# A change to a kernel

A Trainium2 kernel in raw Bass. Each change is traced through the code before it is run; then its result is given, and at the end why.

## The inputs

From the reference program:

~~~python
D_MODEL = 1024
BATCH = 1
SEQ = 512
DEPTH = 1
CHUNK = 64
Q_BLOCK = 128
PLE_DIM = 256
EPS = 1e-6
NEG_INF = -1e30
MLA_HEADS = 8
MLA_Q_RANK = 256
MLA_KV_RANK = 128
MLA_NOPE = 64
MLA_ROPE = 32
MLA_QK = MLA_NOPE + MLA_ROPE
MLA_V = 64
ROPE_THETA = 10000.0
DIFF_HEADS = 4
DIFF_QK = 64
DIFF_V = 2 * DIFF_QK
MIX_WIDTH = MLA_HEADS * MLA_V + DIFF_HEADS * DIFF_V
NUM_BUCKETS = 32
MAX_DISTANCE = 1024
D_FF = 2816
CONV_WIDTH = 3
OFF_Q_LAT = 0
OFF_KV_LAT = OFF_Q_LAT + MLA_Q_RANK
OFF_K_ROPE = OFF_KV_LAT + MLA_KV_RANK
OFF_DIFF_Q = OFF_K_ROPE + MLA_ROPE
OFF_DIFF_K = OFF_DIFF_Q + DIFF_HEADS * 2 * DIFF_QK
OFF_DIFF_V = OFF_DIFF_K + DIFF_HEADS * 2 * DIFF_QK
IN_COLS = OFF_DIFF_V + DIFF_HEADS * DIFF_V
ATT_HEADS = 8
ATT_HEAD_DIM = 128
KV_LATENT = 256
IDX_HEADS = 8
IDX_DIM = 64
TOPK_MAX = 256
ATT_SCALE = ATT_HEAD_DIM ** -0.5
INDEX_SCALE = (IDX_HEADS ** -0.5) * (IDX_DIM ** -0.5)
DN_HEADS = 8
DN_DK = 128
DN_DV = 128
CONV_WIDTH_2 = 4
N_GROUPS = 4
EXPERT_TOPK = 2
def setup_inputs(seed=0):
    out = dict(first_inputs(seed))
    for name, value in second_inputs(seed + 1).items():
        if name != "x":
            out[name + "_2"] = value
    return out
def setup_inputs(seed=0):
    import zlib
    import numpy as np
    out = dict(_drawn_inputs(seed))
    spreads = {}
    factors = {'q_lat_norm_g': 4.518,
     'kv_lat_norm_g': 3.022,
     'mla_q_norm_g': 3.865,
     'mla_k_norm_g': 3.995,
     'lambda_q2': 7.09,
     'conv_b': 4.727,
     'ple_norm_g': 2.765,
     'b_ada_2': 3.912,
     'kv_norm_g_2': 22.82,
     'dn_norm_g_2': 22.091}
    for name, (base, spread) in spreads.items():
        noise = np.random.default_rng([zlib.crc32(name.encode()), seed]).standard_normal(out[name].shape)
        drawn = base * np.exp(spread * noise) if base else spread * noise
        out[name] = jnp.asarray(drawn.astype(out[name].dtype))
    for name, factor in factors.items():
        out[name] = (out[name] * factor).astype(out[name].dtype)
    return out
~~~

## The kernel

This version passes the check below. Parts that the changes do not touch are left out, as marked.

~~~python
import math
from collections import Counter
from contextlib import ExitStack
import numpy as np
import concourse.bass as bass
from concourse import mybir
ALU = mybir.AluOpType
ACT = mybir.ActivationFunctionType
AX = mybir.AxisListType
F32 = mybir.dt.float32
I32 = mybir.dt.int32
P = 128
SEQ, D = 512, 1024
NT, KD = SEQ // P, D // P
# ... lines 15 to 26 left out
KV_LAT, IDX_H, IDX_D = 256, 8, 64
# ... lines 28 to 30 left out
EXPERTS, EFF = 32, 512
# ... lines 32 to 38 left out
OFF_Z = OFF_AB + 16
OFF_GATE = OFF_Z + 1024
N_IN2 = OFF_GATE + 2048
# ... lines 42 to 56 stand in the diff
    ("first_inverse", 0, -231), ("A_turned", 0, -90), ("mask", 0, -42), ("turn", 0, 100), ("lower", 0, 122),
    ("update", 0, 181), ("mask", 1, 206), ("lower", 1, 211), ("qk", 0, 220), ("turn", 1, 229),
    ("v_rows", 0, 233), ("mask", 2, 239), ("update", 1, 249), ("turn", 2, 303), ("mask", 3, 318),
# ... lines 60 to 92 left out
def shape_constants():
    c = np.zeros((P, N_CONST), np.float32)
    def put(name, v):
        a, n = CONSTS[name]
        c[:, a:a + n] = np.asarray(v, np.float32).reshape(P, n)
# ... lines 98 to 110 left out
    put("lower", i >= j)
    put("ones", np.ones((P, P)))
    put("iota", np.broadcast_to(j, (P, P)))
# ... lines 114 to 120 stand in the diff
    even = np.arange(P).reshape(32, 2, 2).transpose(2, 1, 0).reshape(2, 64)
    put("level0_even", -1.0 * level(0)[:, even[0]])
    put("ident_even", (i == j)[:, even[0]])
# ... lines 124 to 134 left out
def build(nc, t, out):
# ... lines 136 to 139 left out
    with ExitStack() as ctx:
        def sem(name):
            return ctx.enter_context(nc.semaphore(name))
# ... lines 143 to 145 left out
        def place(at, *dims):
            n = int(np.prod(dims))
            assert at + n <= FREE_FLOATS, (at, dims)
            v = mem[:, at:at + n]
            if len(dims) == 2:
                v = v.rearrange("p (a b) -> p a b", a=dims[0])
            if len(dims) == 3:
                v = v.rearrange("p (a b c) -> p a b c", a=dims[0], b=dims[1])
            return v
# ... lines 155 to 166 left out
        work = top[0]
        def const(name, *dims):
            a, n = CONSTS[name]
            v = cst[:, a:a + n]
            return v.rearrange("p (a b) -> p a b", a=dims[0]) if dims else v
# ... lines 172 to 174 left out
        def rows(name):
# ... lines 176 to 178 left out
        cut = Counter()
# ... lines 180 to 185 left out
        stat8 = tiny(16)
# ... lines 187 to 190 left out
        eps_col, ln_eps_col = tiny(1), tiny(1)
# ... lines 192 to 202 left out
        w_idx = tiny(NT * 8).rearrange("p (a b) -> p a b", a=NT)
# ... lines 204 to 206 left out
        SLOT, SLOTS = 4096, 3
        ring = work
        hT = place(ring + SLOTS * SLOT, KD, SEQ)
        A0 = ring + (SLOTS + 1) * SLOT
        def areas(parts, at=A0):
            o = {}
            for name, dims in parts:
                o[name] = place(at, *dims)
                at += int(np.prod(dims))
            assert at <= FREE_FLOATS, (at, FREE_FLOATS)
            return o
# ... lines 218 to 249 left out
        uvt_qkv = [place(A0 + 16384 + i * 512, 512) for i in range(3)]
        qkv_rows = place(A0 + 18432, 4, SEQ)
        head_squares = [place(A0 + 20480 + i * 2048, 4, SEQ) for i in range(2)]
# ... lines 253 to 262 stand in the diff
        homes = [[A0 + 20480 + i * 512 for i in range(10)] + [work - NT * D + i * 512 for i in range(6)],
                 [ring + 2 * SLOT + i * 512 for i in range(8)] + [ring + i * 512 for i in range(8)]]
        delta = [{name: place(at_, HG, P) for name, at_ in zip(BUFFERS, home)} for home in homes]
# ... lines 266 to 281 left out
        for B_, at_ in zip(delta, result_home):
# ... lines 283 to 294 left out
        def feature_half(w, k_half, half):
            kk, n = w.shape[1] // 2, w.shape[2] // 2
            return w[:, kk * k_half:kk * (k_half + 1), half * n:(half + 1) * n]
        def token_half(v, k_half, half):
            kk = v.shape[1] // 2
            half = half if v is ffn_hT else 1 - half
            return v[:, kk * k_half:kk * (k_half + 1), half * 256:(half + 1) * 256]
        row_sums = {}
        for name, at_ in row_homes.items():
# ... lines 304 to 312 stand in the diff
            a = at[0]
            at[0] += int(np.prod(dims))
            return place(a, *dims)
# ... lines 316 to 319 left out
        xg = moe(D)
        xgT = moe(2, KD, P)
# ... lines 322 to 330 stand in the diff
        choice_all = moe(2, NT, 32)
        choice = [choice_all[:, j, :, :] for j in range(2)]
        rank_all = moe(NT + 1, 32)
        rank, n_of_e = rank_all[:, 0:NT, :], rank_all[:, NT, :]
# ... lines 335 to 337 left out
        count, place_in = moe(2 * NT), moe(2 * NT)
        gate_of = [moe(NT), moe(NT)]
        token_key = moe(2 * NT)
# ... lines 341 to 347 stand in the diff
        ge = flat_T[:, 1024:1024 + 2 * NT * (BLOCKS + 1)].rearrange("p (a b) -> p a b", a=2 * NT)
        in_block = flat_T[:, 1672:1672 + 2 * NT * BLOCKS].rearrange("p (a b) -> p a b", a=2 * NT)
# ... lines 350 to 357 left out
        first_hot = xg[:, 0:NT * P].rearrange("p (a b) -> p a b", a=NT)
# ... lines 359 to 365 left out
        banks = [ctx.enter_context(nc.psum_tensor(f"bank{i}", [P, 512], F32)) for i in range(8)]
        dve_full, dve_free = sem("dve_ring_full"), sem("dve_ring_free")
        act_full, act_free = sem("act_ring_full"), sem("act_ring_free")
# ... lines 369 to 375 left out
        route_loaded = sem("route_weights_loaded")
# ... lines 377 to 381 left out
        silu_in, silu_out = sem("conv_ready"), sem("silu_ready")
        w_summed, rows_summed = sem("weight_sums_ready"), sem("row_sums_ready")
# ... lines 384 to 389 stand in the diff
        to_pe = sem("dve_to_pe")
        to_pool, from_pool = sem("dve_to_pool"), sem("pool_to_pe")
        line_out, bias_in = sem("bias_line_written"), sem("bias_loaded")
        x_spilled = sem("x_rows_written")
# ... lines 394 to 405 left out
        items = []
        def w3(ap):
            return ap.rearrange("(k p) n -> p k n", p=P)
# ... lines 409 to 415 left out
        W = {k: v[0] if len(v.shape) > 2 or k.startswith("w_") else v for k, v in t.items()}
# ... lines 417 to 471 left out
        N_ONE = len(fast_weights)
        fast_weights += [(items[FIRST_GATE + j][0], FIRST_GATE + j, j // 4, 512, rhs)
                         for j, rhs in ((1, "y"), (2, "h"), (3, "dn"), (4, "h"), (5, "y"), (6, "h"), (7, "dn"))]
        N_FAST = len(fast_weights)
# ... lines 476 to 485 left out
        for n, (_, loads) in enumerate(items):
            slot_total[n % SLOTS] += 16 * len(loads)
            slot_need.append(slot_total[n % SLOTS])
        item_done = []
        mark = {}
# ... lines 491 to 499 left out
        def members(b):
            if b < SINGLES:
                return (b,)
            if b < MAIN:
# ... lines 504 to 510 stand in the diff
        moe_loads += uses[n_main:]
        load_of = {u: i for i, u in enumerate(moe_loads)}
        place_of_load, load_after, holds = [], [], [None] * PLACES
        free_places = list(range(PLACES))
        released = iter(main_uses)
        for i, u in enumerate(moe_loads[:n_main]):
            if not free_places:
                free_places.append(place_of_load[load_of[next(released)]])
            at_ = free_places.pop(0)
# ... lines 520 to 525 stand in the diff
            place_of_load.append(at_)
            holds[at_] = i
        assert all(b is None or moe_loads[b][0] < moe_loads[i][0] or moe_loads[b][0] == moe_loads[i][0]
# ... lines 529 to 534 left out
        place_full = [sem(f"expert_weights_in_place{i}") for i in range(PLACES)]
# ... lines 536 to 574 left out
        def _(pe):
# ... lines 576 to 578 left out
            def bank(ring_name):
                n = done[ring_name]
                free = dve_free if ring_name == "dve" else act_free
                if n >= 4:
                    pe.wait_ge(free, n - 3)
                last_share = last_shares.pop(n % 4 + (0 if ring_name == "dve" else 4), None)
                if last_share is not None:
                    pe.wait_ge(*fast_bank_free(last_share))
                return banks[n % 4 + (0 if ring_name == "dve" else 4)]
            def full(last, ring_name):
                done[ring_name] += 1
                last.then_inc(dve_full if ring_name == "dve" else act_full, 1)
            def taken(ring_name):
                pe.wait_ge(dve_free if ring_name == "dve" else act_free, done[ring_name])
# ... lines 593 to 603 left out
            def product(o, pairs):
                for i, (l, r) in enumerate(pairs):
                    last = pe.matmul(o, l, r, start=(i == 0), stop=(i == len(pairs) - 1))
                return last
# ... lines 608 to 617 left out
            def fast_product(n, shares=range(7)):
                name, item_, _, width, of_rows = fast_weights[n]
# ... lines 620 to 622 left out
                kk = rhs.shape[1] // 2
# ... lines 624 to 628 left out
                def share(i, of_w, of_r):
# ... lines 630 to 640 left out
                    last.then_inc(fast_full, 1)
# ... lines 642 to 795 left out
            def attention(name, qT, kT, K, v_of, out_of, pT):
# ... lines 797 to 809 left out
                def values(h):
                    b = bank("dve")
                    pe.wait_ge(act_free, mark[name, "T", 4 * h + 3])
# ... lines 813 to 858 left out
            def diff_values(n):
                h, q = diff_units[n]
                b = bank("dve")
                pe.wait_ge(act_free, mark["diff", "T", n])
# ... lines 863 to 875 left out
            def out_product(q, c):
                if q == 0:
                    w_out.append(weights("out")[0])
                pe.wait_ge(act_free, mark["out turned", q])
# ... lines 880 to 885 left out
            for n in DIFF_TURNS:
# ... lines 887 to 899 left out
                if q is not None:
                    if q == NT - 1:
                        pe.wait_ge(dve_free, mark["ffn turned", 1])
# ... lines 903 to 969 left out
            x_rows_turned(3)
            mixed_rows(1)
# ... lines 972 to 979 stand in the diff
            used("act")
            by_feature("act", weights("q_idx")[0], hT, 4)
# ... lines 982 to 984 left out
            def q_att(c, m):
                if m == 0:
                    w_att.append(weights("q_att")[0])
                b = bank("act")
# ... lines 989 to 996 stand in the diff
                last = pe.matmul(b[:, q * 8:(q + 1) * 8], const("upper"), gdec[:, q, :], start=True, stop=True)
            full(last, "dve")
            for q in range(NT):
                turn("dve", [S3["small"][:, q, k * P:(k + 1) * P] for k in range(2)])
            pe.wait_ge(act_free, mark["index turned"])
# ... lines 1002 to 1013 stand in the diff
            index_scores(3)
            weights("ukuv")
# ... lines 1016 to 1048 left out
            def head_sums_turned(j):
                pe.wait_ge(act_free, mark["head sums", j])
# ... lines 1051 to 1111 left out
            def delta_step(g, ch, name, lv):
# ... lines 1113 to 1140 left out
                elif name == "update":
                    pe.wait_ge(act_free, mark["turn", at_, lv])
# ... lines 1143 to 1179 left out
                elif name == "w_state" and ch:
                    pe.wait_ge(dve_free, mark["state", g, ch - 1])
                    pe.wait_ge(act_free, mark["w", at_])
                    four("dve", lambda h: B["wT"][:, h, :], lambda h: B["state"][:, h, :])
                    mark["v new", at_] = done["dve"]
                elif name in ("result", "state"):
                    if ch:
                        pe.wait_ge(dve_free, mark["v new", at_])
                    else:
                        pe.wait_ge(act_free, mark["u", at_])
                    v_new = B["v_b" if ch else "u"]
                    if name == "result":
                        pe.wait_ge(act_free, mark["qkT", at_])
# ... lines 1193 to 1222 left out
            turned_at = {}
            def out2_rows(q):
                for c in range(2):
                    if q == 0 and c == 1:
                        pe.wait_ge(fast_read, 5 * N_FAST)
# ... lines 1228 to 1230 left out
            def normal_rows_turned(q):
                to_wait(to_pe)
# ... lines 1233 to 1236 left out
            def routed_rows(q):
                b = bank("dve")
                pe.wait_ge(dve_free, turned_at[q])
                full(product(b[:, 0:36], [(hT[:, k, q * P:(q + 1) * P], w_route[:, k, :]) for k in range(KD)]), "dve")
            pe.wait_ge(mixed_ready, 1)
            assert done["dve"] % 4
            out2_rows(0)
            pe.wait_ge(mixed_ready, 2)
            out2_rows(1)
            normal_rows_turned(0)
            pe.wait_ge(route_loaded, 32)
# ... lines 1248 to 1252 left out
            used("dve")
            normal_rows_turned(2)
            routed_rows(1)
# ... lines 1256 to 1261 stand in the diff
            to_wait(to_pe)
            pe.matmul(b[:, 0:(NT + 1) * 32], const("upper_strict"), flat(both_and_none), start=True, stop=False)
            for r in range(NT):
                later = b[:, 32 * (r + 1):32 * (NT + 1)].rearrange("p (a b) -> p a b", b=32)
                last = pe.matmul(later, const("ones"), both[:, r:r + 1, :].to_broadcast([P, NT - r, 32]),
                                 start=False, stop=(r == NT - 1))
# ... lines 1268 to 1274 stand in the diff
                to_wait(to_pe)
                full(product(banks[7][:, 0:BLOCKS], [(slot_hot[:, n, :], in_block[:, n, :]) for n in range(2 * NT)]),
                     "dve")
# ... lines 1278 to 1285 left out
            def weights_here(n, kind, view):
                out_ = []
                for m in members(SEQUENCE[n]):
                    i = load_of[n, kind, m]
                    pe.wait_ge(place_full[place_of_load[i]], 16 * turn_of_load[i])
                    out_.append(view(place_of_load[i]))
                return out_
            def expert_product(o, lhs, ws, cols, kk, halfway=None):
                if len(ws) == 1:
                    for k in range(kk):
                        if halfway is not None and k == kk // 2:
                            halfway()
# ... lines 1298 to 1303 stand in the diff
                                          start=(k == 0), stop=(k == kk - 1))
                return last_
            def expert_block(n, last=False):
# ... lines 1307 to 1315 left out
                for k in range(EFF // P):
                    turned = pe.transpose(banks[4][:, k * P:(k + 1) * P], hb[:, k::EFF // P], ident)
                turned.then_inc(ht_full, 1)
# ... lines 1319 to 1334 left out
        def _(dve):
            n_of = Counter()
            def V(ins, signal=None):
                signal = dve_step if signal is None else signal
                ins.then_inc(signal, 1)
                n_of[signal] += 1
                dve.wait_ge(signal, n_of[signal])
            def take():
                n = n_of["taken"]
                n_of["taken"] += 1
                dve.wait_ge(dve_full, n + 1)
                return banks[n % 4]
            def wait_next(s, n=1):
                n_of["w", s] += n
                dve.wait_ge(s, n_of["w", s])
            tt, ts, stt = dve.tensor_tensor, dve.tensor_scalar, dve.scalar_tensor_tensor
            def inner(v, n):
                return v[:, :, None].to_broadcast([P, v.shape[1], n])
            def over(v, g):
                return v[:, None, :].to_broadcast([P, g, v.shape[1]])
# ... lines 1355 to 1418 left out
            dve.wait_ge(act_free, mark["latent rows"])
# ... lines 1420 to 1488 left out
            def attention(name, s, scale, bias_of, put):
                def score(n):
# ... lines 1491 to 1522 left out
                V(dve.tensor_copy(S1["yT"][o, h // 2, :], b[o, :]), dve_free)
# ... lines 1524 to 1565 left out
            def weight_sum(n, i):
                _, item_, _, width, _ = fast_weights[n]
# ... lines 1568 to 1572 left out
                kk = w.shape[1] // 2
# ... lines 1574 to 1591 left out
            def fast_results(n, whole, put, then=None):
# ... lines 1593 to 1595 left out
                _, p2, p6, _, p3, p7, p4 = (fast_bank(n, i)[:, 0:cols] for i in range(7))
# ... lines 1597 to 1685 left out
            for n in range(N_FFN):
                name, _, a, width, _ = fast_weights[n]
# ... lines 1688 to 1782 left out
            for q in range(NT):
                b = take()
                V(tt(S3["kvT"][:, :, q * P:(q + 1) * P], b[:, 0:256].rearrange("p (a b) -> p a b", a=2),
# ... lines 1786 to 1798 stand in the diff
                V(ts(S3["sel"][:, q - 1, 0:w], sc, BIG / 2, NEG, ALU.is_gt, ALU.mult))
            def put_dsa(b, h):
                V(dve.tensor_copy(S3["qT"][:, h, :], b[:, :]), dve_free)
# ... lines 1802 to 1805 left out
                V(dve.tensor_copy(delta[g]["tmp"], inner(gdec[:, ch, g * HG:(g + 1) * HG], P)), decay_in[g])
# ... lines 1807 to 1813 left out
            def z_scaled(g, ch):
                dve.wait_ge(act_free, mark["z rows", g, ch])
# ... lines 1816 to 1874 left out
            def delta_step(g, ch, name, lv):
# ... lines 1876 to 1921 left out
                elif name == "w_state" and ch:
                    b = full_bank()
                    dve.wait_ge(act_free, mark["u", at_])
# ... lines 1925 to 1959 left out
            for n in range(N_ONE, N_FAST):
                name, _, c, _, _ = fast_weights[n]
# ... lines 1962 to 1964 left out
                elif name == "br_a":
                    wait_next(sig_out, 4 if n == N_ONE else 2)
# ... lines 1967 to 1974 left out
                if n == N_ONE + 1:
                    dve.wait_ge(act_free, mark["result", 1, NT - 1])
# ... lines 1977 to 1981 left out
            def normalised(q, g, b, signal):
# ... lines 1983 to 2030 left out
            for j in range(2):
                V(tt(choice[j].rearrange(by_group, g=GROUPS),
# ... lines 2033 to 2042 stand in the diff
            def slots_from(b, first, end, signal):
                past_, at_ = slot_past[:, first:end], slice(first, end)
# ... lines 2045 to 2051 stand in the diff
                                       order_f[:, 0:1]))
            V(dve.tensor_copy(order_i[:, 0:1], order_f[:, 0:1]), experts_known)
            V(ts(past, place_of, float(SINGLES), float(HALF), ALU.min, ALU.mult))
# ... lines 2055 to 2070 left out
            def x_in(n):
                for hf in range(2):
                    dve.wait_ge(xt_full, 2 * n + hf + 1)
                    o = xgT[:, n % 2, 4 * hf:4 * hf + 4, :]
                    b4 = banks[hf][:, :].rearrange("p (a b) -> p a b", a=4)
                    tt(o, b4, inner(mod_rows[:, 1, 4 * hf:4 * hf + 4], P), ALU.mult).then_inc(x_scaled, 1)
                    dve.wait_ge(x_scaled, 2 * n + hf + 1)
                    tt(o, o, inner(mod_rows[:, 0, 4 * hf:4 * hf + 4], P), ALU.add).then_inc(xt_taken, 1)
# ... lines 2079 to 2082 left out
            V(dve.tensor_reduce(count, ge[:, :, 1:BLOCKS + 1], AX.X, ALU.add))
            V(tt(in_block, ge[:, :, 0:BLOCKS], ge[:, :, 1:BLOCKS + 1], ALU.subtract))
            V(tt(in_block, in_block, inner(token_key, BLOCKS), ALU.mult))
# ... lines 2086 to 2092 stand in the diff
            V(dve.tensor_copy(spare_i, spare_end[:, EXPERTS - 1:EXPERTS]), tables_ready)
            V(tt(e_tmp[:, :, 0:4], logit[:, :, 0:4], inner(r_g, 4), ALU.subtract), to_act)
# ... lines 2095 to 2104 left out
            def block_out(n, last=False):
                dve.wait_ge(silu_done, n + 1)
                dve.wait_ge(up_full, n + 1)
                tt(hb, hb, banks[3][:, :], ALU.mult).then_inc(hb_ready, 1)
# ... lines 2109 to 2112 left out
                for half, y_taken in enumerate((y0_taken, y1_taken)):
                    dve.wait_ge(y_full, 2 * n + half + 1)
                    at_ = slice(half * 512, half * 512 + 512)
                    tt(yb[:, n % 2, at_], banks[5 + half][:, :], gate_rows[:, 1, at_], ALU.mult).then_inc(y_taken, 1)
# ... lines 2117 to 2134 left out
        def _(act):
            n_of = Counter()
            def C(ins, signal=None):
                signal = act_step if signal is None else signal
                ins.then_inc(signal, 1)
                n_of[signal] += 1
                act.wait_ge(signal, n_of[signal])
            def take():
                n = n_of["taken"]
                n_of["taken"] += 1
                act.wait_ge(act_full, n + 1)
                return banks[4 + n % 4]
            def wait_next(s, n=1):
                n_of["w", s] += n
                act.wait_ge(s, n_of["w", s])
# ... lines 2150 to 2158 left out
            def copy_out(dst, src):
                C(act.activation(dst, src, ACT.Copy), act_free)
# ... lines 2161 to 2222 left out
            def attention(name, s, pT):
                nbuf = pT.shape[1]
                def exp(n):
                    w = (units[n][1] + 1) * P
                    act.wait_ge(dve_free, mark[name, "S", n])
# ... lines 2228 to 2230 left out
                def turned(n):
                    h, q = units[n]
                    if h >= nbuf and q == 0:
                        act.wait_ge(dve_full, mark[name, "PV", h - nbuf])
# ... lines 2235 to 2250 left out
            for n in DIFF_TURNS:
                if n < N_DIFF:
                    w = (diff_units[n][1] + 1) * P
                    for m in range(2):
                        j = 2 * (n % 3) + m
                        act.wait_ge(dve_free, mark["diff", "S", n, m])
# ... lines 2257 to 2259 left out
                if 1 <= n <= N_DIFF:
                    q = diff_units[n - 1][1]
                    if n >= 3:
                        act.wait_ge(dve_full, mark["diff", "PV", n - 3])
# ... lines 2264 to 2275 left out
            def fast_copy(n, i):
# ... lines 2277 to 2280 left out
                act.wait_ge(fast_full, 7 * n + (1, 4)[i])
# ... lines 2282 to 2285 left out
            for n in range(N_QKV):
                name, _, a, width, _ = fast_weights[n]
# ... lines 2288 to 2297 left out
            for i in range(8):
                if i >= 2:
# ... lines 2300 to 2308 stand in the diff
            C(act.activation(beta, sm[:, :, 336:344], ACT.Sigmoid))
# ... lines 2310 to 2319 stand in the diff
                for hf in range(2):
                    copy_out(S3["v"][:, q, hf * 512:(hf + 1) * 512], take()[:, :])
# ... lines 2322 to 2335 left out
            act.wait_ge(fast_full, 7 * N_ONE)
            for j in range(4):
# ... lines 2338 to 2347 left out
                if j >= 2:
                    act.wait_ge(dve_full, mark["lengths", j - 2])
# ... lines 2350 to 2428 left out
            def expert_block(n):
                b = SEQUENCE[n]
                act.wait_ge(gate_full, n + 1)
                act.activation(hb, banks[2][:, :], ACT.Silu).then_inc(silu_done, 1)
                act.wait_ge(ht_full, n + 1)
                act.activation(hbT.rearrange("p a b -> p (a b)"), banks[4][:, :], ACT.Copy).then_inc(ht_taken, 1)
# ... lines 2435 to 2448 left out
        def _(pool):
# ... lines 2450 to 2453 left out
            pool.wait_ge(act_free, mark["bias", DIFF_H - 1])
            pool.dma_start(bias_line, bias_head).then_inc(line_out, 16)
            pool.wait_ge(line_out, 16)
            pool.wait_ge(act_full, mark["rows turned", 0, NT - 1])
# ... lines 2458 to 2470 left out
            def decay_scaled(g, ch):
                pool.wait_ge(decay_out[g], ch + 1)
                b = beta[:, ch, g * HG:(g + 1) * HG][:, :, None].to_broadcast([P, HG, P])
                pool.tensor_tensor(delta[g]["tmp"], delta[g]["decay"], b, ALU.mult).then_inc(scaled_ready[g], 1)
            def delta_step(g, ch, name, lv):
# ... lines 2476 to 2485 left out
                elif name == "mask":
                    pool.wait_ge(act_free, mark["AT", at_])
# ... lines 2488 to 2495 left out
                elif name == "lower":
                    if lv == 0:
                        pool.wait_ge(x0_ready[g], ch + 1)
                        pool.wait_ge(act_free, mark["AT", at_])
# ... lines 2500 to 2504 left out
            for g in range(2):
                decay_scaled(g, 0)
# ... lines 2507 to 2518 stand in the diff
                pool.dma_start(x_rows[q * P:(q + 1) * P, :], x[:, q, :]).then_inc(x_spilled, 16)
            def gather(n):
# ... lines 2521 to 2526 left out
            def scatter(n):
                pool.wait_ge(y0_taken, n + 1)
                pool.wait_ge(y1_taken, n + 1)
                pool.indirect_dma_start(out=y_rows, in_=yb[:, n % 2, :], in_offset=None,
                                        out_offset=bass.IndirectOffsetOnAxis(ap=slot_to[:, SEQUENCE[n]:SEQUENCE[n] + 1], axis=0),
                                        bounds_check=2 * SEQ - 1, oob_is_err=False).then_inc(y_stored[n % 2], 16)
            pool.wait_ge(x_spilled, 16 * NT)
# ... lines 2534 to 2542 left out
            with pool.If(spare_blocks(pool) > 0):
# ... lines 2544 to 2549 left out
                for s in range(2):
                    pool.wait_ge(y_stored[s], 16 * (BLOCKS // 2))
            for s in range(2):
                pool.wait_ge(y_stored[s], 16 * ((MAIN + 1 - s) // 2))
# ... lines 2554 to 2557 left out
        def _(sp):
            def first_row(q):
                sp.dma_start(x[:, q, :], t["x"][0, q * P:(q + 1) * P, :]).then_inc(x_loaded[q], 16)
            first_row(0)
            sp.dma_start(ident, t["shape_constants"][:, 0:P]).then_inc(ident_loaded, 16)
            sp.dma_start(staging[0:KD, 3, :], column_loads[0][1]).then_inc(first_gain_loaded, 16)
            first_row(1)
            for n, (_, loads) in enumerate(items):
# ... lines 2566 to 2568 left out
                if n == 2:
                    for dst, src in column_loads:
                        sp.dma_start(dst, src).then_inc(columns_loaded, 16)
                    sp.dma_start(cst[:, P:], t["shape_constants"][:, P:]).then_inc(constants_loaded, 16)
                    sp.dma_start(wq, w3(W["w_uq"])).then_inc(expand_loaded, 16)
                    sp.dma_start(wkv, w3(W["w_ukv"])).then_inc(expand_loaded, 16)
                if items[n][0] == "mixed":
                    sp.wait_ge(fast_full, 7 * N_QKV)
                    for dst, src in mixed_loads:
                        sp.dma_start(dst, src).then_inc(mixed_loaded, 16)
                    continue
                if n >= SLOTS:
                    sp.wait_ge(*item_done[n - SLOTS])
                if n == FIRST_GATE + 1:
                    sp.wait_ge(dve_free, mark["delta", 1, NT - 1])
                if n == FIRST_GATE + 8:
                    sp.dma_start(x, x_rows.rearrange("(q p) n -> p q n", p=P)).then_inc(x_again, 16)
                if items[n][0] == "out" and items[n - 1][0] != "out":
                    sp.wait_ge(dve_full, mark["mla", "PV", 7])
# ... lines 2588 to 2612 stand in the diff
                        sp.wait_ge(x_gathered, 16)
                    known = order_i[m:m + 1, 0:1] if m < EXPERTS else order_i[m - EXPERTS:m - EXPERTS + 1, 1:2]
                    src = w[bass.ds(sp.value_load(known, min_val=0, max_val=EXPERTS - 1), 1), :, :]
                dst = down_at(at_) if kind == "down" else wide_at(at_)
                sp.dma_start(dst, src.rearrange("e (p k) n -> p (e k) n", p=P)).then_inc(place_full[at_], 16)
            for i in range(n_main):
                load(i)
            sp.wait_ge(y_full, 2 * (MAIN - 1))
            sp.dma_start(x, x_rows.rearrange("(q p) n -> p q n", p=P)).then_inc(x_back, 16)
            for j, name in enumerate(("ln_g_2", "ln_b_2")):
                src = bass.AP(tensor=t[name].tensor, offset=D, ap=[[0, P], [1, D]])
                sp.dma_start(ln_rows[:, j, :], src).then_inc(ln2_loaded, 16)
            sp.wait_ge(tables_ready, 1)
# ... lines 2626 to 2628 left out
            for q in range(NT):
                sp.wait_ge(x_done, q + 1)
                sp.dma_start(out[0, q * P:(q + 1) * P, :], x[:, q, :]).then_inc(out_stored, 16)
            sp.wait_ge(out_stored, 16 * NT)
# ... lines 2633 to 2657 left out
~~~

## The check

Each version is built for the chip and then run in the instruction-level simulator with its race detector on. The run must end, and the outputs must be finite and agree with the reference within bounds. A version can fail by a data race, a semaphore race, a deadlock, NaN or inf, wrong values, a read of memory that it has not written, or a refusal by the build. The simulator fills memory that was never written with NaN and refuses most reads of bytes that still belong to an earlier tile. The race detector takes semaphore waits and drains, with what follows from them, as order. Queue order serves between TensorE's matmuls and transposes, except in the row-tile case below; on another engine it does not order a compute instruction's write after an earlier compute instruction's read, whatever the distance. It also counts as data races, when nothing orders them, two engines on one PSUM bank and 32-partition quadrant, reads included; two matmuls from different row tiles of one tiling mode into one bank and quadrant; and two Pool instructions in which different Q7 cores both read or both write the same 16 partitions, the cores being counted from each operand's start partition. A wait on an engine's compute instruction covers its earlier compute instructions. Most reads of SBUF or PSUM bytes last written under another tensor's name are refused, padding included.

## Change 1, to the kernel above

~~~diff
--- before.py
+++ after.py
@@ -42,15 +42,17 @@
 HG = 4
 LEVELS = 5
 BIG = -3e38
-FIXED = 2
 SINGLES, TWINS, SPARE = 6, 13, 13
 MAIN = SINGLES + TWINS
 BLOCKS = MAIN + SPARE
 HALF = P // 2
 EMPTY = 4096
-ORDER_OF_KINDS = "STTSTSTSTSTTSTTTTTT"
-SEQUENCE = [(SINGLES if kind == "T" else 0) + ORDER_OF_KINDS[:i].count(kind) for i, kind in enumerate(ORDER_OF_KINDS)]
+ORDER_OF_KINDS = "TSTTSTSTSTSTTSTTTTT"
+TWIN_ORDER = (MAIN - 1, *range(SINGLES, MAIN - 1))
+SEQUENCE = [TWIN_ORDER[ORDER_OF_KINDS[:i].count("T")] if kind == "T" else ORDER_OF_KINDS[:i].count("S")
+            for i, kind in enumerate(ORDER_OF_KINDS)]
 SEQUENCE += range(MAIN, BLOCKS)
+FIXED_AT = {0: 0, 30: 30, 31: 31}
 DELTA_PERIOD, DELTA_LAG = 953, 58
 DELTA_TIMES = (
     ("spread", 0, -932), ("gains", 0, -328), ("decay", 0, -304), ("keys", 0, -236),
@@ -114,7 +116,8 @@
     put("token", i + P * np.arange(NT)[None, :])
     put("block_start", np.broadcast_to(P * np.arange(BLOCKS + 1)[None, :], (P, BLOCKS + 1)))
     e = np.arange(EXPERTS)
-    put("key_bias", np.broadcast_to((np.maximum(FIXED - e, 0) * 2.0 ** 20 - e)[None, :], (P, EXPERTS)))
+    first_or_last = np.where(e == 0, 2.0 ** 20, 0.0) - np.maximum(e - 29, 0) * 2.0 ** 20
+    put("key_bias", np.broadcast_to((first_or_last - e)[None, :], (P, EXPERTS)))
     def level(n):
         b = 1 << n
         return (i // (2 * b) == j // (2 * b)) & ((i // b) % 2 == 1) & ((j // b) % 2 == 0)
@@ -253,10 +256,11 @@
         length_rows = [place(work - NT * D + i * SEQ, SEQ) for i in range(2)]
         w_sums_mix = [place(A0 + at_, 4, 256) for at_ in (20480, 21504, 22528, 23840)]
         uvt_ffn = [place(A0 + at_, 512) for at_ in (1024, 1536, 2048)]
-        uvt_mix = [place(A0 + at_, 512) for at_ in (14848, 15360, 15872)]
+        uvt_mix = [place(A0 + at_, 512) for at_ in (10752, 11264, 11776)]
         S3 = areas([("qT", (8, SEQ)), ("q_idx", (4, SEQ)), ("k_idx", (SEQ,)), ("small", (NT, 344)),
                     ("kvT", (2, SEQ)), ("kT", (8, SEQ)), ("v", (NT, D)), ("sel", (3, SEQ)),
                     ("score", (SEQ,)), ("s", (4, SEQ)), ("pT", (2, NT, SEQ))])
+        index_rows = S3["pT"].rearrange("p a b c -> p (a b) c")
         S4 = areas([("yT", (8, SEQ)), ("q", (8, SEQ)), ("k", (8, SEQ)), ("v", (8, SEQ)), ("z", (2, NT, HG * DH))])
         BUFFERS = ("tmp", "decay", "A", "AT", "X", "XT", "L0", "L1",
                    "state", "k_tail", "qk", "qkT", "k_bg", "v_b", "u", "wT")
@@ -304,9 +308,10 @@
             t1, t2, t4 = (place(a, fast_rows[name].shape[1] // 2, 256) for a in at_)
             row_sums[name] = [t1, t2, token_half(fast_rows[name], 0, 1), t4]
         row_sums["hq"] = [place(A0 + 20480 + i * 1024, KD // 2, 256) for i in range(4)]
-        S5 = areas([("yT", (8, SEQ)), ("dnT", (8, SEQ)), ("sig", (4, SEQ)), ("mg", (8, SEQ)), ("tmp", (SEQ,))])
-        PLACES, SPARE_AT = 10, (0, 3, 6, 7, 8, 9)
-        PLACE_AT = [work - NT * D if i is None else work + i * SLOT for i in (8, 4, 5, 2, 0, None, 6, 7, 3, 1)]
+        S5 = areas([("yT", (8, SEQ)), ("dnT", (8, SEQ)), ("sig", (4, SEQ)), ("uvt", (4, SEQ)), ("mg", (8, SEQ))])
+        S5["tmp"] = place(A0 + 20480 + D, SEQ)
+        PLACES, SPARE_AT = 10, (0, 1, 2, 3, 4, 5)
+        PLACE_AT = [work - NT * D if i is None else work + i * SLOT for i in (8, 5, 2, 6, 0, 1, 7, 4, None, 3)]
         M0 = work + (PLACES - 1) * SLOT
         at = [M0]
         def moe(*dims):
@@ -322,9 +327,10 @@
         hb = moe(EFF)
         hbT = moe(EFF // P, P)
         yb = place(CONSTS["chunk_mask"][0], 2, D)
-        ln1_rows, ln1_junk = yb, xg
-        y_of = place(PLACE_AT[1], 2 * NT, D)
-        ln_rows, tail_y = place(PLACE_AT[4], 2, D), place(PLACE_AT[4] + 2 * D, D)
+        ln1_rows, ln1_junk = place(PLACE_AT[7], 2, D), xg
+        y_of = place(PLACE_AT[9], 2 * NT, D)
+        assert PLACE_AT[7] == PLACE_AT[9] + SLOT
+        ln_rows, tail_y = place(PLACE_AT[6], 2, D), place(PLACE_AT[6] + 2 * D, D)
         logit = moe(NT, 36)
         g_hot, e_in, e_tmp = moe(NT, 4), moe(NT, 8), moe(NT, 8)
         hot = [moe(NT, 8), moe(NT, 8)]
@@ -341,7 +347,7 @@
         r_g, r_m1, r_m2, r_t = (moe(NT) for _ in range(4))
         rev = moe(8)
         order_f = moe(2)
-        first_pair, first_key = moe(2, NT), moe(NT)
+        first_pair, first_key = moe(2, NT, 2), moe(NT, 2)
         at_place = moe(EXPERTS)
         w_route = place(M0 + 3 * D, KD, 36)
         flat_T = xgT.rearrange("p a b c -> p (a b c)")
@@ -384,6 +390,7 @@
         fast_full = sem("fast_products_ready")
         fast_copied, fast_read = sem("fast_products_copied"), sem("fast_products_read")
         mixed_ready = sem("mixed_rows_ready")
+        index_relu, index_summed = sem("index_scores_rectified"), sem("index_scores_summed")
         mixed_loaded = sem("mixed_weights_loaded")
         sig_out, sig_used = sem("gates_ready"), sem("gates_used")
         to_act, from_act = sem("dve_to_act"), sem("act_to_dve")
@@ -504,7 +511,7 @@
                 return (SINGLES + 2 * (b - SINGLES), SINGLES + 2 * (b - SINGLES) + 1)
             return (EXPERTS + b - MAIN,)
         uses = [(n, kind, m) for n in range(BLOCKS) for kind in ("gate", "up", "down") for m in members(SEQUENCE[n])]
-        early = [u for u in uses if u[2] < FIXED]
+        early = [u for u in uses if u[2] in FIXED_AT]
         main_uses = [u for u in uses if u[0] < MAIN]
         moe_loads = early + [u for u in main_uses if u not in early]
         n_main = len(moe_loads)
@@ -520,6 +527,7 @@
             load_after.append(holds[at_])
             place_of_load.append(at_)
             holds[at_] = i
+        assert not {6, 7, 8, 9} & {place_of_load[load_of[u]] for u in main_uses if u[0] == MAIN - 1}
         for i in range(n_main, len(moe_loads)):
             at_ = SPARE_AT[(i - n_main) % len(SPARE_AT)]
             load_after.append(holds[at_])
@@ -972,8 +980,8 @@
             mixed_rows(2)
             mixed_rows(3)
             b = bank("act")
-            for hf in range(2):
-                for k in range(KD):
+            for k in range(KD):
+                for hf in range(2):
                     last = pe.matmul(b[64 * hf:64 * hf + 64, :], wmix[:, k, 256:320], hT[:, k, :],
                                      start=(k == 0), stop=(k == KD - 1))
             full(last, "act")
@@ -989,8 +997,6 @@
                 full(product(b[:, :], [(w_att[c][:, k, m * P:(m + 1) * P], hT[:, k, :]) for k in range(KD)]), "act")
                 if m == 3:
                     used("act")
-            q_att(0, 0)
-            q_att(0, 1)
             to_wait(to_pe)
             b = bank("dve")
             for q in range(NT):
@@ -1002,12 +1008,12 @@
             def index_scores(q):
                 for h in range(IDX_H):
                     o = slice(64 * (h % 2), 64 * (h % 2) + 64)
-                    b = bank("dve")
+                    b = bank("act")
                     full(product(b[:, 0:(q + 1) * P], [(S3["q_idx"][o, h // 2, q * P:(q + 1) * P],
-                                                        S3["k_idx"][o, 0:(q + 1) * P])]), "dve")
+                                                        S3["k_idx"][o, 0:(q + 1) * P])]), "act")
             index_scores(1)
-            q_att(0, 2)
-            q_att(0, 3)
+            for m in range(4):
+                q_att(0, m)
             index_scores(2)
             for m in range(4):
                 q_att(1, m)
@@ -1256,6 +1262,7 @@
             routed_rows(2)
             normal_rows_turned(3)
             mark["x normalised"] = nxt[to_pe]
+            mark["last rows turned"] = turned_at[NT - 1]
             routed_rows(3)
             mark["routed"] = done["dve"]
             b = bank("dve")
@@ -1268,7 +1275,11 @@
             full(last, "dve")
             b = bank("dve")
             to_wait(to_pe)
-            full(product(b[:, 0:1], [(first_hot[:, q, :], first_key[:, q:q + 1]) for q in range(NT)]), "dve")
+            for side in range(2):
+                here = slice(side * HALF, side * HALF + HALF)
+                last = product(b[here, 0:1], [(first_hot[:, q, here], first_key[:, q, side:side + 1])
+                                              for q in range(NT)])
+            full(last, "dve")
             taken("dve")
             taken("act")
             def all_slots():
@@ -1298,6 +1309,8 @@
                         last_ = pe.matmul(o, lhs[:, k, :], ws[0][:, k, cols], start=(k == 0), stop=(k == kk - 1))
                     return last_
                 for k in range(kk):
+                    if halfway is not None and k == kk // 2:
+                        halfway()
                     for side, w in enumerate(ws):
                         here = slice(side * HALF, side * HALF + HALF)
                         last_ = pe.matmul(o[here, :], lhs[:, k, here], w[:, k, cols],
@@ -1786,13 +1799,12 @@
                      inner(column("kv_norm_g_2"), P), ALU.mult), dve_free)
             for q in (1, 2, 3):
                 w = (q + 1) * P
-                sc, tm = S3["score"][:, 0:w], S3["s"][:, 0, 0:w]
+                sc = S3["score"][:, 0:w]
+                wait_next(index_relu)
                 for h in range(IDX_H):
-                    V(ts(sc if h == 0 else tm, take()[:, 0:w], 0.0, w_idx[:, q, h:h + 1], ALU.max, ALU.mult),
-                      dve_free)
-                    if h:
-                        V(tt(sc, sc, tm, ALU.add))
-                V(tt(sc, sc, const("causal_mask")[:, 384 - q * P:512], ALU.add))
+                    V(stt(sc, index_rows[:, h, 0:w], w_idx[:, q, h:h + 1],
+                          sc if h else const("causal_mask")[:, 384 - q * P:512], ALU.mult, ALU.add),
+                      index_summed if h == IDX_H - 1 else None)
                 for _ in range(TOPK // 8):
                     V(dve.max(top8, sc))
                     V(dve.match_replace(sc, top8, sc, BIG))
@@ -2033,10 +2045,15 @@
                      hot[j][:, :, None, :].to_broadcast([P, NT, GROUPS, PER_GROUP]),
                      g_hot[:, :, :, None].to_broadcast([P, NT, GROUPS, PER_GROUP]), ALU.mult))
             V(tt(both, choice[0], choice[1], ALU.add), to_pe)
-            V(tt(first_pair, choice_all[:, :, :, 0], token_key.rearrange("p (j a) -> p j a", j=2), ALU.mult))
-            V(tt(first_key, first_pair[:, 0, :], first_pair[:, 1, :], ALU.add))
+            first_two = members(SEQUENCE[0])
+            first_two = slice(FIXED_AT[first_two[0]], FIXED_AT[first_two[1]] + 1)
+            V(tt(first_pair, choice_all[:, :, :, first_two],
+                 token_key.rearrange("p (j a) -> p j a", j=2)[:, :, :, None].to_broadcast([P, 2, NT, 2]), ALU.mult))
+            V(tt(first_key, first_pair[:, 0, :, :], first_pair[:, 1, :, :], ALU.add))
             V(dve.tensor_copy(flat(rank_all), take()[:, 0:(NT + 1) * 32]), dve_free)
-            V(tt(first_hot, over(const("iota"), NT), inner(rank[:, :, 0], P), ALU.is_equal), to_pe)
+            V(tt(first_hot.rearrange("p q (s a) -> p q s a", s=2),
+                 const("iota")[:, None, None, 0:HALF].to_broadcast([P, NT, 2, HALF]),
+                 rank[:, :, first_two, None].to_broadcast([P, NT, 2, HALF]), ALU.is_equal), to_pe)
             V(stt(key, n_of_e, 32.0, const("key_bias"), ALU.mult, ALU.add))
             V(tt(pairs_of, over(key, EXPERTS), inner(key, EXPERTS), ALU.is_gt))
             V(dve.tensor_reduce(place_of, pairs_of, AX.X, ALU.add))
@@ -2045,7 +2062,7 @@
                 V(ts(past_, b, float(SEQ - EMPTY), -float(SEQ), ALU.is_ge, ALU.mult))
                 V(stt(slot_token[:, at_], b, float(EMPTY), past_, ALU.add, ALU.add), slots_known)
                 V(ts(slot_to[:, at_], b, float(EMPTY), None, ALU.add), signal)
-            slots_from(take()[:, 0:1], 0, 1, dve_free)
+            slots_from(take()[:, 0:1], SEQUENCE[0], SEQUENCE[0] + 1, dve_free)
             my_place = const("token")[:, 0:1]
             V(ts(at_place, place_of, my_place, None, ALU.is_equal))
             V(dve.tensor_tensor_reduce(at_place, at_place, const("iota")[:, 0:EXPERTS], 1.0, 0.0, ALU.mult, ALU.add,
@@ -2086,7 +2103,8 @@
             V(stt(place_in, count, -float(P), dest_all, ALU.mult, ALU.add))
             V(tt(slot_hot, over(const("iota"), N2), inner(place_in, P), ALU.is_equal), to_pe)
             take()
-            slots_from(banks[7][:, 1:BLOCKS], 1, BLOCKS, dve_free)
+            slots_from(banks[7][:, 0:MAIN - 1], 0, MAIN - 1, None)
+            slots_from(banks[7][:, MAIN:BLOCKS], MAIN, BLOCKS, dve_free)
             V(ts(at_place, spare_end, my_place, None, ALU.is_le))
             V(dve.tensor_reduce(order_f[:, 1:2], at_place, AX.X, ALU.add))
             V(ts(order_i[:, 1:2], order_f[:, 1:2], float(EXPERTS - 1), None, ALU.min))
@@ -2300,9 +2318,6 @@
                     act.wait_ge(sig_used, i - 1)
                 C(act.activation(S2["sig"][:, i % 2, :], take()[:, :], ACT.Sigmoid), act_free)
                 C(act.activation(stat8[:, 15:16], eps_col, ACT.Copy), sig_out)
-            copy_out(S3["k_idx"], take()[:, :])
-            for m in range(4):
-                copy_out(S3["q_idx"][:, m, :], take()[:, :])
             root(stat[:, 0:NT])
             wait_next(to_act)
             sm = S3["small"]
@@ -2310,10 +2325,24 @@
             au = sm[:, :, 264:272]
             C(act.activation(au, au, ACT.Exp, scale=-1.0))
             C(act.activation(au, au, ACT.Ln, bias=const("ones")[:, 0:1]), from_act)
+            copy_out(S3["k_idx"], take()[:, :])
+            for m in range(4):
+                copy_out(S3["q_idx"][:, m, :], take()[:, :])
             wait_next(to_act)
             C(act.activation(eg, eg, ACT.Exp), from_act)
-            for m in range(8):
+            def index_rectified(q):
+                if q > 1:
+                    act.wait_ge(index_summed, q - 1)
+                for h in range(IDX_H):
+                    C(act.activation(index_rows[:, h, 0:(q + 1) * P], take()[:, 0:(q + 1) * P], ACT.Relu), act_free)
+                C(act.activation(stat8[:, 15:16], eps_col, ACT.Copy), index_relu)
+            index_rectified(1)
+            for m in range(4):
                 copy_out(S3["qT"][:, m, :], take()[:, :])
+            index_rectified(2)
+            for m in range(4, 8):
+                copy_out(S3["qT"][:, m, :], take()[:, :])
+            index_rectified(3)
             for m in range(8):
                 copy_out(S3["kT"][:, m, :], take()[:, :])
             for q in range(NT):
@@ -2507,12 +2536,13 @@
             for g, ch, (name, lv) in DELTA_ORDER:
                 if name != "filler":
                     delta_step(g, ch, name, lv)
-            pool.wait_ge(fast_full, 7 * N_FAST)
+            pool.wait_ge(fast_full, 7 * N_ONE + 7)
+            pool.dma_start(w_route[:, :, 0:4], w3(W["w_route_grp_2"])).then_inc(route_loaded, 16)
+            pool.dma_start(w_route[:, :, 4:36], w3(W["w_route_exp_2"])).then_inc(route_loaded, 16)
+            pool.wait_ge(fast_full, 7 * N_FAST - 14)
             for j, name in enumerate(("ln_g_2", "ln_b_2")):
                 src = bass.AP(tensor=t[name].tensor, offset=0, ap=[[0, P], [1, D]])
                 pool.dma_start(ln1_rows[:, j, :], src).then_inc(ln_loaded, 16)
-            pool.dma_start(w_route[:, :, 0:4], w3(W["w_route_grp_2"])).then_inc(route_loaded, 16)
-            pool.dma_start(w_route[:, :, 4:36], w3(W["w_route_exp_2"])).then_inc(route_loaded, 16)
             pool.wait_ge(mod_back, 16)
             for q in range(NT):
                 pool.wait_ge(to_pe, mark["x normalised", q])
@@ -2588,25 +2618,24 @@
                     sp.dma_start(x, t["x"][0].rearrange("(q p) n -> p q n", p=P)).then_inc(x_reloaded, 16)
                 for dst, src in loads:
                     sp.dma_start(dst, src).then_inc(w_full[n % SLOTS], 16)
-            place_free = [(fast_full, 7 * N_FAST), (fast_full, 7 * N_FAST - 14), (fast_full, 7 * N_FAST),
-                          item_done[len(items) - 3], item_done[len(items) - 2], (x_spilled, 16 * NT),
-                          (to_pe, mark["x normalised"]), (to_pe, mark["x normalised"]), (dve_full, mark["routed"]),
-                          item_done[len(items) - 1]]
-            first_known = next(i for i, (_, _, m) in enumerate(moe_loads) if m >= FIXED)
+            place_free = [(fast_full, 7 * N_FAST), (fast_full, 7 * N_FAST), item_done[len(items) - 3], (mixed_ready, 2),
+                          item_done[len(items) - 2], item_done[len(items) - 1], item_done[len(items) - 1],
+                          (to_pe, mark["x normalised"]), (x_spilled, 16 * NT), (dve_full, mark["routed"])]
+            first_known = next(i for i, (_, _, m) in enumerate(moe_loads) if m not in FIXED_AT)
             def load(i):
                 at_ = place_of_load[i]
                 if load_after[i] is None:
                     sp.wait_ge(*place_free[at_])
                     if PLACE_AT[at_] == work - NT * D:
-                        sp.wait_ge(dve_full, mark["routed"])
+                        sp.wait_ge(dve_full, mark["last rows turned"])
                 else:
                     n_, kind_, _ = moe_loads[load_after[i]]
                     used_ = {"gate": (gate_full, n_ + 1), "up": (up_full, n_ + 1), "down": (y_full, 2 * n_ + 2)}[kind_]
                     sp.wait_ge(*used_)
                 _, kind, m = moe_loads[i]
                 w = t[{"gate": "w_gate_2", "up": "w_up_2", "down": "w_down_2"}[kind]][0]
-                if m < FIXED:
-                    src = w[m:m + 1, :, :]
+                if m in FIXED_AT:
+                    src = w[FIXED_AT[m]:FIXED_AT[m] + 1, :, :]
                 else:
                     sp.wait_ge(experts_known, 1)
                     if i == first_known:
~~~

### Trace

1. Hunks in order:
- Block order: the first block becomes twin block 18; `FIXED_AT` holds experts 0, 30 and 31.
- `key_bias`: first/last bias.
- `uvt_mix` moves, and `index_rows` views `S3["pT"]`.
- `S5`: `uvt` added, `mg` and `tmp` moved. `PLACE_AT` is permuted and `SPARE_AT` changes.
- `ln1_rows`, `y_of` and `ln_rows` move; `first_pair` and `first_key` widen.
- Semaphores `index_relu` and `index_summed`; the `early` set; a place assert.
- PE: k_idx loop swapped, index scores moved to the act ring, q_att order, first-slot product in two halves, `halfway` for twins.
- DVE: index sums, first keys, slot columns.
- ACT: new order and `index_rectified`.
- Pool: earlier route load and a different wait for the first norm rows.
- SP: `place_free` and fixed expert sources.

2. Block order. "TSTTSTSTSTSTTSTTTTT" has 19 letters, with S at 1, 4, 6, 8, 10, 13 (six) and 13 T. `SEQUENCE[0]` = 18, whose members are 6+2·12 = 30 and 31. `SEQUENCE[1]` = 0, with member 0. The remaining T entries run 6..17, so each main block appears once.

3. Do places 0, 30 and 31 really go to those experts? The bias is +2^20 for e=0, -2^20 for 30 and -2^21 for 31. The count term is at most 512·32 = 16384, so it cannot cross 2^20. `place_of` counts larger keys, giving 0, 30, 31. Magnitudes near 2^21 keep integers exact in fp32. Fixed loads read `w[FIXED_AT[m]]`, which agrees.

4. Load places. `early` is block 0's six uses (gate30, gate31, up30, up31, down30, down31), then expert 0's three. Those are the first nine `main_uses`, so load order equals use order and place = i mod 10. Main loads number 6·3+13·6 = 96. The last block takes loads 90..95, places 0..5: the new assert holds and `SPARE_AT` names the same six. Place 8 (`x`) last holds load 88, block n=17, and `x_back` waits `y_full` 2·18 = 36, which covers it. Places 6, 7 and 9 (loads 86, 87, 89) are also n=17.

5. First slots. `first_pair` is [P,2,NT,2]; its operands are `choice_all[:, :, :, 30:32]` and `token_key` broadcast to the same shape. `first_hot` compares iota 0..63 with `rank[:, :, 30:32]`, again matching shapes. PE forms `b[0:64]` and `b[64:128]` from `first_hot[:, q, here]` and `first_key[:, q, side:side+1]`. The two outputs are on different quadrants, so each `start` clears its own bits only (the Trainium skill's PSUM page: the zero region is bank × written quadrants). They are column tiles of full K, not row tiles. `to_wait(to_pe)` follows `first_hot`, and DVE wrote `first_key` earlier.

6. Slot columns. DVE writes column 18 first, then 0..17, then 19..31: together all 32. `signal=None` falls to `dve_step`, so `dve_free` still gets one increment for bank 7. `slots_known` now gets three. Could a gather at a count of 2 read an unwritten column? The gather's wait lines are left out. A count of 2 comes after columns 18 and 0..17, which is every main block; columns 19..31 are written before `tables_ready`. The wait for spare gathers is not printed either. Nothing printed contradicts it.

7. Index ring order. PE act ring: k_idx, 4 q_idx, 8 scores (q=1), 4 q_att, 8 scores, 4 q_att, 8 scores, then ukuv. ACT takes: k_idx, 4 q_idx, 8, qT 0..3, 8, qT 4..7, 8, kT. These match. The dve ring loses 24 and the act ring gains 24, both multiples of 4, so bank phases and `assert done["dve"] % 4` are unaffected.

8. Does ACT's later k_idx copy deadlock? PE can fill k_idx and three q_idx banks, then blocks on the fourth. ACT is at `root` and `wait_next(to_act)`, whose source is the mixed rows, issued earlier on PE. ACT then frees the banks. The second `wait_next(to_act)` needs the `upper` product, which PE issues after q_idx and before `index_scores(1)`. No cycle closes.

9. `index_rows` handoff. ACT relus eight rows, then raises `index_relu` once; DVE waits 1, 2, 3. DVE raises `index_summed` at h=7; ACT waits 1 before q=2 and 2 before q=3. The q=3 reads precede the later DVE score signals which `act.wait_ge(dve_free, mark[name, "S", n])` awaits before pT is reused. At h=0 the addend is the causal mask slice of width 512-(384-128q) = 128(q+1) = w. The `stt` takes an SBUF [P,1] scalar, which is legal. The sum keeps its head order, so top-k sees equal values. pT occupies A0+21344..25440; its older users precede the PE work ACT waits on, as far as the printed lines show.

10. k_idx interleave: outputs at partitions 0 and 64, each with its own `start` at k=0; quadrants differ. Closed.

11. S5 layout. yT 0..4096, dnT 4096..8192, sig 8192..10240, uvt 10240..12288, mg 12288..16384 relative to A0. `uvt_mix` at 10752, 11264, 11776 ends at 12288, exactly. The union stays inside the old 8192..16384.

12. `tmp` at A0+21504..22016 lies over `w_sums_mix[1]` (21504..22528). Is it written while PE still reads those sums? Its users are left out. The old `tmp` sat in slot 7, released only at "x normalised", and the new place lies beside `ln1_junk` = `xg`. That fits a use in the residual rows after the fast products, where DVE has already waited for later PE products. A use inside the fast products would be a race; the printed lines do not show one.

13. `w_route` at M0+3072 = A0+23552, 288 floats, ends at 23840: exactly the hole between `w_sums_mix[2]` (ends 23552) and `[3]`. Its load after 7·N_ONE+7 meets no mix sum. The hq sums also cover it; the uses of that name are left out.

14. `ln1_rows` in slot 4 (yT) waits 7·N_FAST-14. The last two items read h and dn, so PE's last y item is finished; the old slot-4 weight load used the same threshold. Its release is `x normalised`, after DVE's last read.

15. `place_free`. Slots 8, 5, 2, 0, 1, 3 keep their old waits. Slot 6 (sig, uvt) waits `mixed_ready` 2, the last count printed on PE; the incrementing lines are left out. Slot 7 (mg) waits the last item's completion, once the second output products have read mg. The x place waits the spill and PE's last turned rows. `y_of` spans slots 3 and 4, and the assert on adjacency holds (3+1).

16. `halfway` in twins runs once, at k = kk//2, before the matmuls that use the second half. A single block already did this; block 0 as a twin now needs it.

17. Weighing: no certain fault is found. The riskiest new access is `tmp` over `w_sums_mix[1]`, followed by slot 6's release at `mixed_ready` 2. Neither is closed by a printed line; the exact fit of the moved buffers and step 4's place arithmetic speak for a consistent layout. A race there is the main alternative. The forecast is a pass.

Verdict before the run: it passes the check (chance of passing: 73 in 100).

### Result

The version passed the check. It also gave the right result on a Trainium2 chip.

## Why change 1 passed

A near version deadlocked:

~~~text
DeadlockException: Deadlock detected!
simulate(): machine quiescent with 42 timeline(s) still parked — deadlock:
  core 0 I-12238: parked on SemWait { wait: SyncWait { sync_type: semaphore, id: 100, ant_name: Some("dve_ring_full"), wait_mode: sem_ge_imm, wait_value: Some(366), wait_reg: None }, receive_overhead_ns: 7 }
  core 0 I-15047: parked on SemWait { wait: SyncWait { sync_type: semaphore, id: 142, ant_name: Some("dve_to_act"), wait_mode: sem_ge_imm, wait_value: Some(4), wait_reg: None }, receive_overhead_ns: 8 }
[cut]
~~~

From that version to this one:

~~~diff
--- before.py
+++ after.py
@@ -1310,4 +1310,6 @@
                     return last_
                 for k in range(kk):
+                    if halfway is not None and k == kk // 2:
+                        halfway()
                     for side, w in enumerate(ws):
                         here = slice(side * HALF, side * HALF + HALF)
~~~

The first block is now a twin: `ORDER_OF_KINDS = "TSTTSTSTSTSTTSTTTTT"` makes `SEQUENCE[0]` block 18, with members 30 and 31. `expert_product` called `halfway` only in its `len(ws) == 1` branch. The passing kernel before the change began with an "S", so its first block took that branch. With two weights the call has to stand in the `for k in range(kk)` loop too, and the two added lines put it there, once, at `k == kk // 2`, before the matmuls on the second half.

The near version lacks exactly those lines. A `halfway` passed for block 0 is then never called, and whatever PE issues inside it is missing. Its message shows a wait parked on `dve_ring_full` at 366 and another on `dve_to_act` at 4. That fits a dve-ring product that PE never issued: likely the one inside `all_slots`, `full(product(banks[7][:, 0:BLOCKS], ...), "dve")`, which DVE's `take()` before `slots_from(banks[7]...)` waits for. ACT's wait on `dve_to_act` would follow, since DVE signals `to_act` after that point. The message does not name the instructions, and the call that passes `halfway` is left out. The deciding rule comes from the code: a semaphore wait ends only if its increment is issued.

The trace in hindsight. Step 16 treats the deciding place: a single block already called `halfway`, and block 0 as a twin now needs it. It rests on the left-out call in `expert_block`, and does not say what a missing call would cost. Step 17 ranks other accesses as riskiest.

Step 6 holds at "`slots_known` now gets three": the line in `slots_from` increments it, and the calls cover column 18, columns 0..17 and columns 19..31, so three is right, and its "A count of 2 comes after columns 18 and 0..17" also holds. 

Steps 12 and 15 left doubts on `tmp` and on slot 6; the passing run settles both for the simulator. Steps 6, 12, 13 and 15 rested on left-out lines.

To carry over. When a change sends a call site down another branch of a helper, here the first block from one weight to two, check that the new branch honours every argument, above all a callback that issues instructions others wait for.
